# Transformer block: two gated FFNs around neighborhood and latent attention

A Trainium2 kernel in Tile, and a series of changes to it. Each change is traced through the code, then its result is given.

Every instruction is first recorded by `Plan` through engine proxies; `touch` derives dependencies from the column runs of `m32`, `memr`, `psum` and the DRAM tiles, and `issue` emits the operations in a computed order through `keep_in_program_order`. Tensors are hand-cut views of these few tiles, reused through `Ring` objects, and Tile adds the semaphores. Matrix products in `mm3` run in float32r with each operand split into a rounded high part and a remainder, three matmuls per product. The first FFN leaves its result in `h[n]` and `h1`; the mixer then runs four pairs of neighborhood heads and eight latent-attention heads, whose rotary part is formed by 64 rows of `Q` against 64 key rows. `w_out_a` and `w_out_b` project both halves back, add the residual from `h1` and prepare the input of the second FFN.

## The inputs

The reference program's inputs, by name, type and shape:

~~~text
x: float32 [1, 512, 1024]
ffn1_pre_g: float32 [1, 1024]
ffn1_w_gu: float32 [1, 1024, 5632]
ffn1_w_down: float32 [1, 2816, 1024]
ffn1_post_g: float32 [1, 1024]
mix_pre_g: float32 [1, 1024]
w_in: float32 [1, 1024, 1952]
na_rpb: float32 [1, 8, 15, 31]
mla_q_norm_g: float32 [1, 256]
mla_w_uq: float32 [1, 256, 768]
mla_kv_norm_g: float32 [1, 128]
mla_w_ukv: float32 [1, 128, 1024]
na_out_norm_g: float32 [1, 512]
mla_out_norm_g: float32 [1, 512]
w_out: float32 [1, 1024, 1024]
mix_post_g: float32 [1, 1024]
ffn2_pre_g: float32 [1, 1024]
ffn2_w_gu: float32 [1, 1024, 5632]
ffn2_w_down: float32 [1, 2816, 1024]
ffn2_post_g: float32 [1, 1024]
~~~

## The kernel

This version passes the check below. Parts that the changes do not touch are left out, as marked.

~~~python
import math
from bisect import bisect_left, bisect_right
from contextlib import ExitStack
from heapq import heapify, heappop, heappush
import numpy as np
import concourse.bass as bass
import concourse.tile as tile
from concourse import mybir
from concourse._compat import with_exitstack
F32 = mybir.dt.float32
F32R = mybir.dt.float32r
AF = mybir.ActivationFunctionType
ALU = mybir.AluOpType
AX = mybir.AxisListType
P = 128
D = 1024
S = 512
NT = S // P
KD = D // P
FF = 2816
NFC = FF // P
GW = 64
GR = 8
EPS = 1e-6
NH = 8
TAIL = 3
class Ring:
    def __init__(self, items):
        self.items = items
        self.i = 0
    def get(self):
        r = self.items[self.i % len(self.items)]
        self.i += 1
        return r
class Plan:
    ahead, margin = 250, 0
    TAIL = {"ACT": 95, "DVE": 75, "POOL": 45, "PE": 176}
    LAG = {"ACT": 60, "DVE": 50, "POOL": 85, "PE": 120, "SP": 60}
    def __init__(self, tc):
        self.tc, self.ops, self.maps, self.lead = tc, [], {}, 0
        nc = tc.nc
        self.engines = {"ACT": nc.scalar, "DVE": nc.vector, "POOL": nc.gpsimd, "PE": nc.tensor, "SP": nc.sync}
    def engine(self, name):
        plan = self
        class Engine:
            def __getattr__(self, op):
                return lambda *a, **k: plan.add(name, op, a, k)
        return Engine()
    @staticmethod
    def runs(x):
        name, ap = x.tensor.name, [list(d) for d in x.ap]
        kind = name.rsplit("_", 1)[0]
        if kind in ("h1", "h2", "gd0", "gd1"):
            n = math.prod(c for _, c in ap)
            return [((kind, 0), [(x.offset, x.offset + n)])]
        if kind not in ("m32", "memr", "psum"):
            return []
        pitch, parts = ap[0]
        p0, o = divmod(x.offset, pitch)
        runs = [(o, o + 1)]
        for step, c in sorted(ap[1:], key=lambda d: abs(d[0])):
            if step == 0 or c == 1:
                continue
            lo, hi = runs[0][0], runs[-1][1]
            if abs(step) <= hi - lo:
                a, b = (0, step * (c - 1))[:: 1 if step > 0 else -1]
                runs = [(lo + a, hi + b)]
            else:
                runs = sorted((a + step * i, b + step * i) for i in range(c) for a, b in runs)
        if kind == "psum":
            return [((kind, 0), sorted({(a // 512 * 512, (b + 511) // 512 * 512) for a, b in runs}))]
        halves = [i for i in range(2) if p0 < 64 * i + 64 and p0 + parts > 64 * i]
        return [((kind, i), runs) for i in halves]
    def touch(self, n, key, lo, hi, write, deps):
        starts, pieces = self.maps.setdefault(key, ([0], [(None, ())]))
        for x in (lo, hi):
            i = bisect_right(starts, x) - 1
# ... lines 78 to 80 left out
        for i in range(bisect_left(starts, lo), bisect_left(starts, hi)):
            w, readers = pieces[i]
            if w is not None and w != n:
                deps.add(w)
            if write:
                deps.update(r for r in readers if r != n)
                pieces[i] = (n, ())
            elif not readers or readers[-1] != n:
                pieces[i] = (w, readers + (n,))
    def add(self, eng, op, a, k):
        is_ap = lambda x: hasattr(x, "ap") and hasattr(x, "offset")
        outs = [x for x in (*a[:1], k.get("out"), k.get("accum_out")) if x is not None and is_ap(x)]
        ins = [x for x in (*a[1:], *(v for n, v in k.items() if n not in ("out", "accum_out"))) if is_ap(x)]
        n, deps = len(self.ops), set()
        for x in ins:
# ... lines 96 to 98 left out
        for x in outs:
            for key, runs in self.runs(x):
                for lo, hi in runs:
                    self.touch(n, key, lo, hi, True, deps)
        cols = max(math.prod(c for _, c in list(x.ap)[1:]) for x in outs[:1] + ins)
        kind = lambda x: x.tensor.name.rsplit("_", 1)[0]
        size = math.prod(c for _, c in list(outs[0].ap))
# ... lines 106 to 128 left out
    def place(self, prio, back):
# ... lines 130 to 141 left out
        while done < n:
# ... lines 143 to 187 left out
            for j in after[i]:
                same = ops[j][0] == e and not xfer
                est[j] = max(est[j], s + busy if same else end + (self.LAG[e] + ops[j][6] if back else self.LAG[ops[j][0]]))
                left[j] -= 1
                if not left[j]:
                    heappush(soon[ops[j][0]], (est[j], prio[j], j))
            self.span = max(free.values())
        return start
    def issue(self, rounds=6):
        n = len(self.ops)
        f = [[] for _ in range(n)]
        b = [list(o[4]) for o in self.ops]
        for j, d in enumerate(b):
            for i in d:
                f[i].append(j)
        self.after = f, b
        self.left = [len(x) for x in b], [len(x) for x in f]
        prio, best = list(range(n)), None
        for r in range(rounds):
            start = self.place(prio, 0)
            if best is None or self.span < best[0]:
                best = self.span, start
            late = self.place([-s for s in start], 1)
            prio = [p - o[9] for p, o in zip(late, self.ops)]
        for i in sorted(range(n), key=lambda i: (best[1][i], i)):
            eng, op, a, k = self.ops[i][:4]
            r = getattr(self.engines[eng], op)(*a, **k)
            self.tc.keep_in_program_order(r)
def r_(ap):
    return ap.bitcast(F32R)
@with_exitstack
def hybrid_block(ctx, tc, A, out):
    nc = tc.nc
    plan = Plan(tc)
    ACT, DVE, POOL, PE, SP = (plan.engine(e) for e in ("ACT", "DVE", "POOL", "PE", "SP"))
    NCOL, N32 = 53184, 14144
    sb = ctx.enter_context(tc.tile_pool(name="sb", bufs=1))
    pp = ctx.enter_context(tc.tile_pool(name="pp", bufs=1, space=bass.MemoryType.PSUM))
    dp = ctx.enter_context(tc.tile_pool(name="dp", bufs=1, space=bass.MemoryType.DRAM))
    m32 = sb.tile([P, N32], F32, name="m32")
    mem = sb.tile([P, NCOL - N32], F32R, name="memr").bitcast(F32)
    at = [0, 0]
    psum = pp.tile([P, 8 * 512], F32, name="psum")
    h1 = dp.tile([S, D], F32, name="h1")
    h2 = dp.tile([S, D], F32, name="h2")
    gd = [dp.tile([NFC * P, S], F32, name=f"gd{i}") for i in range(2)]
    def bank(i, n=512):
        return psum[:, i * 512 : i * 512 + n]
    def new(n):
        at[0] += n
        assert at[0] <= N32
        return m32[:, at[0] - n : at[0]]
    def newr(n):
        at[1] += n
        assert at[1] <= NCOL - N32
        return mem[:, at[1] - n : at[1]]
    ident = new(P)
    tokt = new(NT * 64).rearrange("p (n c) -> p n c", n=NT)
    gout = new(8)
    ones = new(2)
    ors = [new(8) for _ in range(2)]
    nhalf = new(1)
    zero = new(1)
    stat = Ring([new(8) for _ in range(24)])
    raws = Ring([new(1024) for _ in range(3)])
    his = Ring([newr(1024) for _ in range(4)])
    los = Ring([newr(1024) for _ in range(4)])
    big = new(5248)
    gbuf, scr = big[:, :2048], big[:, 2048:]
    def cut(n, k, o=0):
        return Ring([scr[:, o + i * n : o + (i + 1) * n] for i in range(k)])
    tmps = cut(1024, 3)
    sqr = scr[:, 2688:3200]
    bst = Ring([new(8) for _ in range(8)])
    gbs = Ring([gbuf[:, :1024], gbuf[:, 1024:]])
    hall = new(4096)
    h = [hall[:, n * 1024 : (n + 1) * 1024] for n in range(NT)]
    tbl = h[3][:, 512:]
    mask = h[2][:, 512:768]
    tts = [new(1024)]
    R0 = at[1]
    def reg(o, n):
        assert R0 + o + n <= NCOL - N32
        return mem[:, R0 + o : R0 + o + n]
    xb = [0, 4096]
    def xt(k, t0, t1):
        out = []
        for a in range(2):
            o = a * 2048 + k * 256
            if t1 <= 256 or t0 >= 256:
                out.append(reg(xb[t0 // 256] + o + t0 % 256, t1 - t0))
            else:
                v = reg(xb[0] + o, 256)
                out.append(bass.AP(tensor=v.tensor, offset=v.offset, ap=[v.ap[0], [xb[1] - xb[0], 2], [1, 256]]))
        return out
    DVE.memset(nhalf, -0.5)
    DVE.memset(ones, 1.0)
    DVE.memset(zero, 0.0)
    def load_g(name, n=1024):
        t = gbs.get()
        v = A[name]
        SP.dma_start(t[:, :n], bass.AP(tensor=v.tensor, offset=v.offset, ap=[[0, P], [1, n]]))
        return t
    def split(dst_hi, dst_lo, src, eng=DVE):
        ACT.copy(r_(dst_hi), src)
        n = src.shape[-1]
        for c in [slice(i, i + 512) for i in range(0, n, 512)] if eng is POOL else [slice(0, n)]:
            eng.tensor_tensor(r_(dst_lo[..., c]), src[..., c], dst_hi[..., c], ALU.subtract)
    def fetch(src, n=1024):
        raw = raws.get()[:, :n]
        SP.dma_start(raw, src)
        return raw
    def load_w(src, n=1024, eng=DVE, raw=None, to=None):
        raw = fetch(src, n) if raw is None else raw
        hi, lo = to or (his.get()[:, :n], los.get()[:, :n])
        split(hi, lo, raw, eng)
        return hi, lo
    def mm(ps, a, b, start, stop):
        return PE.matmul(ps, r_(a), r_(b), start=start, stop=stop, skip_group_check=True)
    def mm3(ps, a, b, start, stop):
        mm(ps, a[0], b[0], start, False)
        mm(ps, a[0], b[1], False, False)
        mm(ps, a[1], b[0], False, stop)
    def rstd(ms, st=stat):
        r = st.get()[:, 0:1]
        POOL.tensor_tensor(r, ms, nhalf, ALU.pow)
        return r
    def row_rms(src, scratch, scale, eps, st=stat):
        s = st.get()
        ACT.activation(scratch, src, AF.Square, scale=scale, accum_out=s[:, 0:1])
        DVE.tensor_scalar(s[:, 1:2], s[:, 0:1], eps, None, ALU.add)
        return rstd(s[:, 1:2], st)
    def norm(n, g, t=None, sq=None, st=stat):
        t = tmps.get() if t is None else t
        r = row_rms(h[n], t if sq is None else sq, 1.0 / 32, EPS, st)
        DVE.scalar_tensor_tensor(t, h[n], r, g, ALU.mult, ALU.mult)
        return t
    def put_xT(n, t, banks, raw=None):
        for hf in range(2):
            b = bank(banks[hf])
# ... lines 328 to 336 left out
            ]
            split(d[0], d[1], bv)
            if raw is not None:
                ACT.copy(raw[:, hf * 512 : hf * 512 + 512], b)
    def ffn(w_gu, w_dn, gpost, on_tile, L, first, resid, mid_tile=None, rs=None):
        direct, steps = L["direct"], L["steps"]
        gdr = gd[0 if rs is not None else 1].rearrange("(c p) t -> c p t", p=P)
        ws = {}
        def load_gu(c):
            for u in range(2):
                i = 2 * c + u
                hi, lo = load_w(w_gu[i], **L["own"].get(i, {}))
                ws[c, u] = (hi.rearrange("p (k j) -> p k j", k=KD), lo.rearrange("p (k j) -> p k j", k=KD))
# ... lines 350 to 374 left out
        A_ = {}
# ... lines 376 to 399 left out
        def winograd(c):
# ... lines 401 to 403 left out
            B = L["B"]
            def prod(ps, i, b):
                ah, al_ = A_[c][i]
                bh, bl = (v.rearrange("p (k t) -> p k t", k=4) for v in B[b])
                for k in range(4):
                    ks = slice(k * P, k * P + P)
                    mm3(ps, (ah[:, ks], al_[:, ks]), (bh[:, k, :], bl[:, k, :]), k == 0, k == 3)
# ... lines 411 to 420 left out
            G, U = gates.get(), ups.get()
# ... lines 422 to 435 left out
        def after(c):
            if 0 < c < direct - 1:
                load_gu(c + 1)
            for f in steps.get(c, ()):
                f()
            if c == direct - 1:
                operands(direct)
# ... lines 443 to 468 left out
        def load_gT(c):
            raw = half_g.get()
            SP.dma_start(raw, gdr[c])
            m = slots[c]
            gT[c] = (m[:, :512], m[:, 512:])
            split(m[:, :512], m[:, 512:], raw)
        half_g = Ring([gbuf[:, 1024:1536], gbuf[:, 1536:], tts[0][:, :512], tts[0][:, 512:]])
        def down(c, n, w, first, last, hfs=(0, 1)):
            t = slice(n * P, (n + 1) * P)
            for (a, b) in ((0, 0), (0, 1), (1, 0)):
                for hf in hfs:
                    mm(bank(at[n, hf]), gT[c][a][:, t], w[b][:, hf * 512 : hf * 512 + 512],
                       first and a + b == 0, last and a == 1)
# ... lines 482 to 517 left out
        def down_pairs():
            gs = Ring(range(4))
            W = {i: weight_operands(i, c0 + 2 * i) for i in range(4)}
# ... lines 521 to 525 left out
            def products(n, pairs, fresh):
                for i in pairs:
                    G = gate_operands(gs.get(), c0 + 2 * i, n)
                    for b, l, r in terms[:: -1 if i == n_pairs - 1 else 1]:
                        mm3(bank(b), G[l], W[i][r], b > 3 and fresh and i == 0, i == n_pairs - 1)
                    if n == 2 and 4 + i < n_pairs:
                        W[4 + i] = weight_operands(4 + i, c0 + 8 + 2 * i)
            def join(to, spare, last, back):
                p1, u2, u3 = spare
                ACT.copy(p1, bank(4))
# ... lines 536 to 611 left out
    def wino_steps(x, B, like):
        at = {"11": (0, 0), "21": (1, 0), "22": (1, 1), "T1": (0, 0), "T2": (1, 1), "T3": (0, 1), "T4": (1, 0)}
        def put(name):
            return lambda: split(like(B[name][0]), like(B[name][1]), x(*at[name]))
        def less(eng, a, b, out):
            return lambda: eng.tensor_tensor(x(*out), x(*a), x(*b), ALU.subtract)
        sums = {
            "T1": less(DVE, (0, 1), (0, 0), (0, 0)), "T3": less(DVE, (1, 1), (0, 1), (0, 1)),
            "T2": less(DVE, (1, 1), (0, 0), (1, 1)), "T4": less(DVE, (1, 0), (1, 1), (1, 0)),
        }
        return put, sums
    def tok_rows(v, n):
        return bass.AP(tensor=v.tensor, offset=v.offset + n * 16 * D, ap=[[D, 16], [GW * D, GR], [1, D]])
    def load_bias(i):
        v = A["rpb"]
        for c in range(16):
            src = bass.AP(tensor=v.tensor, offset=v.offset + i * 15 * 256 + 8 + c, ap=[[256, GR], [64, 32], [1, 32]])
            SP.dma_start(tts[i][GR * c : GR * c + GR, :], src)
# ... lines 630 to 640 left out
    def two(c, x, k0, k1):
        v, w = x[2 * c], x[2 * c + 1]
        return bass.AP(tensor=v.tensor, offset=v.offset + k0 * P,
                       ap=[v.ap[0], [w.offset - v.offset, 2], [1, (k1 - k0) * P]])
    def load_wx(c, k0, k1, eng=SP):
        eng.dma_start(two(c, wraw, k0, k1), A["ffn1_w_gu"][2 * c : 2 * c + 2].rearrange("u p c -> p u c")[:, :, k0 * P : k1 * P])
    def split_wx(c, k0, k1, eng=ACT):
        hi, lo, src = (two(c, x, k0, k1) for x in (his.items, los.items, wraw))
        if eng is ACT:
            ACT.copy(r_(hi), src)
        else:
            DVE.tensor_copy(r_(hi), src)
        DVE.tensor_tensor(r_(lo), src, hi, ALU.subtract)
    def load_xT(k0, k1):
        SP.dma_start(xall[:, k0:k1, :], A["xT"][k0:k1].rearrange("k p t -> p k t"))
    def split_xT(k):
        hi, lo = (
            bass.AP(tensor=v.tensor, offset=v.offset, ap=[v.ap[0], [xb[1] - xb[0], 2], [1, 256]])
            for v in (reg(xb[0] + a * 2048 + k * 256, 256) for a in range(2))
        )
        src = xraw[k].rearrange("p (a t) -> p a t", a=2)
        ACT.activation(r_(hi), src, AF.Copy, scale=gcol[:, k : k + 1])
        DVE.scalar_tensor_tensor(r_(lo), src, gcol[:, k : k + 1], hi, ALU.mult, ALU.subtract)
# ... lines 664 to 698 left out
    def all_rows(b, v, o):
        parts = reg(o, 512), reg(o + 512, 512)
        split(*parts, v)
        for i in range(2):
            mm(bank(b), oner, parts[i], i == 0, i == 1)
# ... lines 704 to 717 left out
    def load_wv():
        gm.append(load_g("mix_pre_g"))
        for u in range(4):
            o = 18432 + 2048 * u
            wv.append(load_w(A["w_v"][u], to=(reg(o, 1024), reg(o + 1024, 1024))))
    def mix_xT(n):
        put_xT(n, mixt[n], (2 * n, 2 * n + 1))
    def mid1(n):
        if n == 0:
            load_wv()
            load_bias(0)
        if n > 1:
            mix_xT(n - 2)
    def after1(n, t):
        mixt[n] = t
        SP.dma_start(h1[n * P : (n + 1) * P, :], h[n])
        mixt[n] = norm(n, gm[0], mixt[n], psum[:, 2 * n * 512 : (2 * n + 2) * 512])
    def pairs(spots):
        return {k: (reg(a, 1024), reg(b, 1024)) for k, (a, b) in spots.items()}
    his_los = mem[:, :7168]
    B1 = pairs({k: (8192 + 2048 * i, 9216 + 2048 * i) for i, k in enumerate(("11", "21", "22", "T1", "T2", "T3", "T4"))})
    def scale(k):
        return lambda: DVE.scalar_tensor_tensor(xraw[k], xraw[k], gcol[:, k : k + 1], rs, ALU.mult, ALU.mult)
    put, sums = wino_steps(lambda i, j: xall[:, 4 * i : 4 * i + 4, 256 * j : 256 * j + 256], B1,
# ... lines 742 to 756 left out
    scb, trb, pob, prb = Ring((0, 1)), Ring((2, 3)), Ring((4, 5)), Ring((6, 7))
    def nb():
        return prb.get()
    V = reg(8192, 4096).rearrange("p (n c) -> p n c", n=NT)
    def put_v(V, n, ps):
        v = V[:, n, :]
        f = lambda o, s: bass.AP(tensor=v.tensor, offset=v.offset + o, ap=[v.ap[0], [256, 4], [s, 2], [1, 64]])
        split(f(0, 192), f(64, 64), ps.rearrange("p (j e d) -> p j e d", j=4, e=2))
# ... lines 765 to 777 left out
    def qk_pair(j):
        m = reg(15360 + 3200 * (j % 2), 3200)
        t4 = [m[:, 1152 + i * 512 : 1664 + i * 512] for i in range(4)]
        qk[j] = [(m[:, 0:576], t4[0], t4[1]), (m[:, 576:1152], t4[2], t4[3])]
        for u in range(2):
            wh, wl = (a.rearrange("p (k c) -> p k c", k=KD) for a in load_w(A["w_qk"][2 * j + u]))
            ps = bank(nb())
            for k in range(KD):
                mm3(ps, (wh[:, k, :], wl[:, k, :]), xt(k, 0, S), k == 0, k == KD - 1)
            for e in range(2):
                q, kh, kl = qk[j][e]
                src = ps[e * 64 : e * 64 + 64, :]
                a, b = e * 64, 64 - e * 64
                if u == 0:
                    ACT.activation(r_(q[a : a + 64, :S]), src, AF.Copy, scale=-0.125)
                    DVE.scalar_tensor_tensor(r_(q[b : b + 64, :S]), src, -0.125, q[a : a + 64, :S], ALU.mult, ALU.subtract)
                    DVE.tensor_copy(r_(q[:, S:]), q[:, 0:64])
                else:
                    ACT.copy(r_(kh[a : a + 64]), src)
                    DVE.tensor_tensor(r_(kl[a : a + 64]), src, kh[a : a + 64], ALU.subtract)
                    ACT.copy(r_(kh[b : b + 64]), src)
                    POOL.tensor_copy(r_(kl[b : b + 64]), kl[a : a + 64])
    oT = {}
    oA = reg(26624, 4096)
    Q_AT = (7168, 5120, 18432, 19456, 20480, 4096, 6144, 25600)
    W_AT = ((12288, 12800, 13312, 13824), (7168, 7680, 21504, 22016), (18432, 18944, 22528, 23040), (23552, 24064, 15872, 17920))
    sqs = [h[0][:, 512:], tts[0][:, :512]]
    def put_o(j, ps, c0=0):
        m = oA[:, j * 1024 : (j + 1) * 1024] if j < 4 else reg(Q_AT[2 * j - 7], 1024)
        oT[j] = (m[:, :512], m[:, 512:])
# ... lines 808 to 812 left out
        def square(o):
            if g:
                POOL.tensor_tensor(o, ps, ps, ALU.mult)
            else:
                ACT.activation(o, ps, AF.Square)
# ... lines 818 to 824 left out
    def o_rstd(g, ns):
        b = bank(trb.get(), 8)
        w = 2 * len(ns)
        for i, v in enumerate((sqs[g], sqr)[: g + 1]):
            for n, t in enumerate(ns):
                PE.matmul(b[:, 2 * n : 2 * n + 2], v[:, t * P : (t + 1) * P], ones, start=i + n == 0,
                          stop=i == g, skip_group_check=True)
        s = stat.get()[:, :w]
        DVE.tensor_scalar(s, b[:, :w], 1.0 / 512, EPS, ALU.mult, ALU.add)
        r = ors[g][:, 2 * ns[0] : 2 * ns[0] + w]
        POOL.tensor_tensor(r, s, nhalf.to_broadcast([P, w]), ALU.pow)
        return ors[g][:, ::2]
    def by_column(l, k, o, outs):
        DVE.reciprocal(l[:, :k], l[:, :k])
        v = bass.AP(tensor=l.tensor, offset=l.offset, ap=[l.ap[0], [1, k], [0, 64]])
        POOL.tensor_copy(o.rearrange("p (k c) -> p k c", k=k), v)
        for n, out in enumerate(outs):
            PE.transpose(out, o[:, n * P : (n + 1) * P], ident)
    def na_bias(hd):
        tt = tts[hd // 4].rearrange("p (r j c) -> p r j c", r=GR, j=4)[:, :, hd % 4, :]
        tm = tmr.get()
        rev = tt[:, ::-1, ::-1].rearrange("p r c -> p c r")
        f = lambda x: x.rearrange("p (c r) -> p c r", r=GR)
        z = zero.to_broadcast([P, 16, GR])
        POOL.tensor_tensor(f(tm[:, :256]), f(mask), rev, ALU.subtract)
        for p, o in ((slice(0, 64), 0), (slice(64, P), 16)):
            POOL.tensor_tensor(f(tm[p, 256:]), z[p], rev[p, o : o + 16, :], ALU.subtract)
        return tm
    tmr = Ring([gbuf[:, 384 * i : 384 * i + 384] for i in range(3)])
    tms = {}
    def na_pair(j):
# ... lines 856 to 859 left out
        for e in range(2):
            hd = 2 * j + e
            for x in (hd, hd + 1):
                if x < NH and x not in tms:
                    tms[x] = na_bias(x)
            tm = tms[hd]
            q, kh, kl = heads[e]
            pt = pts.get()
            ph, pl = pt[:, :896], pt[:, 896:]
            for n in range(NT):
# ... lines 870 to 873 left out
                if n < 3:
                    for i, k in enumerate((kh, kl)):
                        mm(ps, qn, k[:, n * P : n * P + 256], i == 0, i == 1)
                    sc = half.get()
                    DVE.tensor_tensor_reduce(out=sc, in0=ps, in1=tm[:, :256], scale=1.0, scalar=3.0e38,
                                             op0=ALU.add, op1=ALU.min, accum_out=mn)
                else:
                    for i, k in enumerate((kh, kl)):
                        k = k.rearrange("p (m t) -> p m t", m=NT)[:, 0:NT:3, :]
                        mm(ps.rearrange("p (m t) -> p m t", m=2), qn, k, i == 0, i == 1)
                    sc = half.get()[:, :P]
                    for p, o in ((slice(0, 64), P), (slice(64, P), 0)):
                        DVE.tensor_tensor_reduce(out=sc[p], in0=ps[p, o : o + P], in1=tm[p, 256:], scale=1.0,
                                                 scalar=3.0e38, op0=ALU.add, op1=ALU.min, accum_out=mn[p])
                ACT.activation(sc, sc, AF.Exp, bias=mn, scale=-1.0, accum_out=l[:, 2 * n + e : 2 * n + e + 1])
                L = sc.shape[-1]
                bt = bank(trb.get(), L)
# ... lines 891 to 893 left out
                if n < 3:
                    split(ph[:, c : c + 256], pl[:, c : c + 256], bt)
                else:
                    f = lambda x: bass.AP(tensor=x.tensor, offset=x.offset + 832, ap=[x.ap[0], [-832, 2], [1, 64]])
                    split(f(ph), f(pl), bt.rearrange("p (m t) -> p m t", m=2))
            if e:
                o, r = gbuf[:, 1152:1664], bank(trb.get())
                v = r[:, 448:]
                v = bass.AP(tensor=v.tensor, offset=v.offset, ap=[v.ap[0], [-448, 2], [1, 64]])
                by_column(l, 8, o, [r[:, 64 + n * P : 192 + n * P] for n in range(3)] + [v])
                ACT.copy(o, r)
            for m in range(NT):
                c0, c1 = max(256 * m - 64, 0), min(256 * m + 192, 896)
                t0 = max(P * m - 64, 0)
                v = V[:, m, hd * P : (hd + 1) * P]
                for i, pr in enumerate((ph, pl)):
                    mm(po[e][:, t0 : t0 + c1 - c0], v, pr[:, c0:c1], m + i == 0, m == NT - 1 and i == 1)
            a, b = e * 64, 64 - e * 64
            ACT.copy(ov[a : a + 64], po[e][b : b + 64])
            DVE.tensor_tensor(ov[a : a + 64], po[e][a : a + 64], ov[a : a + 64], ALU.add)
        DVE.tensor_tensor(o, ov, o, ALU.mult)
        put_o(j, o)
    pts = Ring([reg(21760, 1792), reg(23552, 1792)])
    qk_pair(0)
    for hd in range(2):
        tms[hd] = na_bias(hd)
    load_bias(1)
    na_pair(0)
    qk_pair(1)
    na_pair(1)
    qk_pair(2)
    na_pair(2)
    qk_pair(3)
    SP.dma_start(tbl, A["tbl"])
    SP.dma_start(tokt.rearrange("p n c -> p (n c)"), A["tokt"])
    na_pair(3)
    rA = o_rstd(0, range(NT))
    gc = (gbuf[:, 1792:], h[2][:, 768:896])
    v = A["g_c"]
    for t, o in zip(gc, (0, 256)):
        SP.dma_start(t, bass.AP(tensor=v.tensor, offset=v.offset + o, ap=[[0, P], [1, t.shape[-1]]]))
    cb = [t[:, :512] for t in h]
    wc = [load_w(A["w_c"][u], 832) for u in range(4)]
    prep = Ring(list(range(6)))
    cT = reg(14336, 4096).rearrange("p (a b t) -> p a b t", a=2, b=4)
    cTh = [cT[:, 0, i, :] for i in range(4)]
    cTl = [cT[:, 1, i, :] for i in range(4)]
    def latent(n):
        ps = bank(nb(), 416)
        for k in range(KD):
            w = [a.rearrange("p (k c) -> p k c", k=2)[:, k % 2, :] for a in wc[k // 2]]
            mm3(ps, xt(k, n * P, (n + 1) * P), w, k == 0, k == KD - 1)
        s = stat.get()
        ACT.activation(cb[n][:, :256], ps[:, :256], AF.Square, scale=1.0 / 16, accum_out=s[:, 0:1])
        ACT.activation(cb[n][:, 256:384], ps[:, 256:384], AF.Square, scale=128.0 ** -0.5, accum_out=s[:, 1:2])
        DVE.tensor_scalar(s[:, 2:4], s[:, 0:2], EPS, None, ALU.add)
        r = stat.get()
        POOL.tensor_tensor(r[:, 0:2], s[:, 2:4], nhalf.to_broadcast([P, 2]), ALU.pow)
        r1, r2 = r[:, 0:1], r[:, 1:2]
        c = cb[n]
        DVE.scalar_tensor_tensor(c[:, 0:256], ps[:, 0:256], r1, gc[0], ALU.mult, ALU.mult)
        DVE.scalar_tensor_tensor(c[:, 256:384], ps[:, 256:384], r2, gc[1], ALU.mult, ALU.mult)
        tk = tokt[:, n, :]
        DVE.tensor_tensor(c[:, 384:416], ps[:, 384:416], tk[:, 0:32], ALU.mult)
        v = ps[:, 400:416]
        v = bass.AP(tensor=v.tensor, offset=v.offset, ap=[v.ap[0], [-16, 2], [1, 16]])
        DVE.tensor_tensor(c[:, 416:448].rearrange("p (a c) -> p a c", a=2), v,
                          tk[:, 32:64].rearrange("p (a c) -> p a c", a=2), ALU.mult)
        v = [bass.AP(tensor=x.tensor, offset=x.offset, ap=[x.ap[0], [0, 2], [1, 32]])
             for x in (c[:, 384:416], c[:, 416:448])]
        DVE.tensor_tensor(c[:, 448:512].rearrange("p (a c) -> p a c", a=2), v[0], v[1], ALU.add)
    def latent_T(n):
        b = bank(prep.get())
        for i in range(4):
            PE.transpose(b[:, i * P : (i + 1) * P], cb[n][:, i * P : (i + 1) * P], ident)
        t = slice(n * P, (n + 1) * P)
        split(cT[:, 0, :, t], cT[:, 1, :, t], b.rearrange("p (b t) -> p b t", b=4))
    for n in range(NT):
        latent(n)
    for n in range(NT):
        latent_T(n)
    raw = raws.get()
    for u in range(2):
        SP.dma_start(raw[:, 512 * u : 512 * u + 512].rearrange("p (h c) -> p h c", h=NH),
                          A["w_ukv"].rearrange("p (h u c) -> p h u c", u=2, h=NH)[:, :, u])
    w = load_w(None, raw=raw, to=(reg(12288, 1024), reg(13312, 1024)))
    wk, wv = ([x[:, o : o + 512] for x in w] for o in (0, 512))
    V2 = reg(0, 4096).rearrange("p (n c) -> p n c", n=NT)
    def latent_v(n):
        ps = bank(prep.get())
        t = slice(n * P, (n + 1) * P)
        mm3(ps, (cTh[2][:, t], cTl[2][:, t]), wv, True, True)
        put_v(V2, n, ps)
    for n in range(NT):
        latent_v(n)
    Q = {}
    wq = {}
    def q_weights(u):
        raw = raws.get()
        to, src = raw.rearrange("p (i c) -> p i c", i=8), A["w_uq"][u].rearrange("p (i c) -> p i c", i=8)
        for o, c0, c1 in ((0, 0, 96), (96, 80, 96), (112, 64, 80)):
            SP.dma_start(to[:, :, o : o + c1 - c0], src[:, :, c0:c1])
        wq[u] = [x.rearrange("p (k h c) -> p k h c", k=2, h=4) for x in load_w(None, raw=raw)]
    def q_head(hd):
        hi, lo = wq[hd // 4]
        i = hd % 4
        ps = bank(prep.get())
        for k in range(2):
            mm3(ps, (hi[:, k, i, :], lo[:, k, i, :]), (cTh[k], cTl[k]), k == 0, k == 1)
        q = reg(Q_AT[hd], 1024)
        Q[hd] = (q[:, :512], q[:, 512:])
        DVE.tensor_tensor(ps, ps, tbl, ALU.mult)
        split(q[:, :512], q[:, 512:], ps)
    q_weights(0)
    q_weights(1)
    for hd in range(NH):
        q_head(hd)
    kbuf = [(cTh[3], cTl[3])]
    for o in range(4):
        m = reg(21504 + 1024 * o, 1024)
        kbuf.append((m[:, :512], m[:, 512:]))
    kbuf += [(cTh[i], cTl[i]) for i in (0, 1, 2)]
    def rope_rows(hd):
        k = cT[64:128, :, 3, :]
        d = kbuf[hd][0][64:128, :]
        step = kbuf[hd][1].offset - kbuf[hd][0].offset
        o = r_(bass.AP(tensor=d.tensor, offset=d.offset, ap=[d.ap[0], [step, 2], [1, 512]]))
        POOL.dma_start(o, r_(k))
    def k_pair(j):
        ps = bank(prep.get())
        w = [a[:, j * P : (j + 1) * P] for a in wk]
        mm3(ps, w, (cTh[2], cTl[2]), True, True)
        for e in range(2):
            hd = 2 * j + e
            kh, kl = kbuf[hd]
            split(kh[0:64], kl[0:64], ps[e * 64 : e * 64 + 64, :])
    def mla_pair(j, hf):
        po = bank(pob.get())
        c0 = hf * 256
        o = osr.get()
        l = stat.get()
        for e in range(2):
            hd = 2 * j + e
            kt = kbuf[hd]
            qh, ql = Q[hd]
            pt = pts.get()
            ph, pl = (pt[:, a * 1024 : (a + 1) * 1024].rearrange("p (m t) -> p m t", m=NT) for a in range(2))
            for n in (2 * hf, 2 * hf + 1):
                t = slice(n * P, (n + 1) * P)
                ps = bank(scb.get())
                mm3(ps, (qh[:, t], ql[:, t]), kt, True, True)
                s = stat.get()
                DVE.tensor_reduce(s[:, 0:1], ps, AX.X, ALU.min)
                sc = half.get()
                i = 2 * (n % 2) + e
                ACT.activation(sc, ps, AF.Exp, bias=s[:, 0:1], scale=-1.0, accum_out=l[:, i : i + 1])
                bt = bank(trb.get())
                for m in range(NT):
                    PE.transpose(bt[:, m * P : (m + 1) * P], sc[:, m * P : (m + 1) * P], ident)
                t = slice(n % 2 * P, (n % 2 + 1) * P)
                split(ph[:, :, t], pl[:, :, t], bt.rearrange("p (m t) -> p m t", m=NT))
            pe = po[:, e * 256 : (e + 1) * 256]
            for m in range(NT):
                v = V2[:, m, hd * P : (hd + 1) * P]
                mm(pe, v, ph[:, m, :], e == 0 and m == 0, False)
                mm(pe, v, pl[:, m, :], False, m == NT - 1)
            a, b = e * 64, 64 - e * 64
            ACT.copy(o[a : a + 64], pe[b : b + 64])
            DVE.tensor_tensor(o[a : a + 64], pe[a : a + 64], o[a : a + 64], ALU.add)
        r = rowb.get()
        by_column(l, 4, tts[0][:, 512:768], [r[:, :P], r[:, P:]])
        DVE.tensor_tensor(o, r, o, ALU.mult)
        put_o(4 + j, o, c0)
    scb, trb, pob, prb = Ring((0, 1)), Ring((2, 3)), Ring((4,)), Ring((5, 6))
    rowb = Ring([bank(7)[:, :256], bank(7)[:, 256:]])
    pts = Ring([reg(8192, 2048), reg(10240, 2048)])
    half, osr = cut(512, 4), cut(256, 2, 2048)
    def w_out_a(n, hf):
        t, c = slice(n * P, (n + 1) * P), slice(hf * 512, hf * 512 + 512)
        ps = bank(nb())
        for j in range(4):
            oh, ol = oT[j]
            mm3(ps, (oh[:, t], ol[:, t]), (wa[j][0][:, c], wa[j][1][:, c]), j == 0, j == 3)
        ACT.activation(h[n][:, c], ps, AF.Copy, scale=rA[:, n : n + 1])
    def w_b(j):
        to = [reg(o, 512) for o in W_AT[j]]
        step = [b - a for a, b in zip(W_AT[j][::2], W_AT[j][1::2])]
        raw = fetch(A["w_out"][4 + j]).rearrange("p (a c) -> p a c", a=2)
        hi, lo = (bass.AP(tensor=x.tensor, offset=x.offset, ap=[x.ap[0], [d, 2], [1, 512]])
                  for x, d in zip(to[::2], step))
        split(hi, lo, raw, POOL)
        return to[:2], to[2:]
    def w_out_b(n, b0, hr, mg=None):
        t = slice(n * P, (n + 1) * P)
        mx = h[n]
        SP.dma_start(hr, h1[n * P : (n + 1) * P, :])
        ps = psum[:, b0 * 512 : b0 * 512 + 1024]
        for j in range(4):
            oh, ol = oT[4 + j]
            for hf in range(2):
                c = slice(hf * 512, hf * 512 + 512)
                mm3(ps[:, c], (oh[:, t], ol[:, t]), (wb[j][0][hf], wb[j][1][hf]), j == 0, j == 3)
        DVE.scalar_tensor_tensor(mx, ps, rB[:, n : n + 1], mx, ALU.mult, ALU.add)
        mg = mx if mg is None else mg
        if mg is not mx:
            DVE.tensor_tensor(mg, mx, gp, ALU.mult)
        sq = reg(14336, 1)
        sq = r_(bass.AP(tensor=sq.tensor, offset=sq.offset, ap=[sq.ap[0], [2048, 2], [1, 512]]))
        r = row_rms(mx.rearrange("p (a c) -> p a c", a=2), sq, 1.0 / 32, EPS, bst)
        if mg is mx:
            DVE.tensor_tensor(mg, mx, gp, ALU.mult)
        DVE.scalar_tensor_tensor(mx, mg, r, hr, ALU.mult, ALU.add)
        SP.dma_start(h2[n * P : (n + 1) * P, :], mx)
        r = row_rms(mx.rearrange("p (a c) -> p a c", a=2), sq, 1.0 / 32, EPS, bst)
        DVE.scalar_tensor_tensor(hr, mx, r, gn, ALU.mult, ALU.mult)
        put_xT(n, hr, (2, 3), mx)
    for hd in range(1, NH - 1):
        rope_rows(hd)
    for j in range(4):
        k_pair(j)
    rope_rows(NH - 1)
    wa = [load_w(A["w_out"][j], eng=POOL) for j in range(4)]
    gp, gn = load_g("mix_post_g"), load_g("ffn2_pre_g")
    wb = [w_b(0)]
    parts = [(n, hf) for n in (2, 3, 0, 1) for hf in range(2)]
    for i, (j, hf) in enumerate(((0, 1), (0, 0), (1, 1), (1, 0), (2, 1), (3, 1))):
        mla_pair(j, hf)
        for _ in range((2, 1, 1, 1, 2, 1)[i]):
            w_out_a(*parts.pop(0))
        if i == 1:
            wb.append(w_b(1))
        if i == 3:
            wb += [w_b(2), w_b(3)]
    rB = o_rstd(1, (2, 3))
    xb[1] = 26624
    mla_pair(2, 0)
    w_out_b(2, 5, raws.get())
    mla_pair(3, 0)
    w_out_b(3, 5, raws.get())
    ACT.activation(scr[:, 0:1], half.items[3][:, 0:1], AF.Silu)
    o_rstd(1, (0, 1))
    w_out_b(0, 5, tmps.get(), tmps.items[2])
    w_out_b(1, 0, tmps.get(), tmps.items[2])
    def after2(n, t):
        for hf in range(2):
            c = slice(hf * 512, hf * 512 + 512)
            SP.dma_start(tok_rows(out, n)[:, :, c], h[n][:, c])
    B2 = pairs({"11": (xb[0], xb[0] + 2048), "21": (xb[0] + 1024, xb[0] + 3072), "22": (xb[1] + 1024, xb[1] + 3072)}
               | {k: (4096 + 2048 * i, 5120 + 2048 * i) for i, k in enumerate(("T1", "T2", "T3", "T4"))})
    h4 = hall.rearrange("p (n k t) -> p n k t", n=NT, k=KD)
    put, sums = wino_steps(lambda i, j: h4[:, 2 * j : 2 * j + 2, 4 * i : 4 * i + 4, :], B2,
                           lambda v: v.rearrange("p (k n t) -> p n k t", k=4, n=2))
    steps2 = {1: [sums["T1"], sums["T3"], sums["T2"], put("T1"), sums["T4"]], 2: [put("T2"), put("T3"), put("T4")]}
    L2 = {
        "tmp": cut(1024, 3), "sums": (hall[:, :2048], gbuf),
        "sets": (reg(12288, 7168), reg(19456, 7168), his_los), "B": B2, "steps": steps2, "direct": 3,
        "own": {4: {"to": (reg(20480, 1024), reg(24576, 1024)), "eng": POOL}},
        "order": lambda c: c % 2,
        "pairs": (3, 8, 4), "w_at": (19456, 0, 7168, -8192),
        "g_at": ((14336, 15360), (16384, 17408), (26624, 27648), (28672, 29696)),
        "slots": (18432, 25600, 0, 1024), "w_last": 19456,
    }
    ffn(A["ffn2_w_gu"], A["ffn2_w_down"], "ffn2_post_g", after2, L2, (256, 0), lambda n: h2[n * P : (n + 1) * P, :])
    plan.issue()
def _tables():
    c = np.arange(S) // GR
    r = np.arange(S) % GR
    inv = (1.0 / (np.float32(10000.0) ** (np.arange(8, dtype=np.float32) / np.float32(8)))).astype(np.float32)
    ang = np.concatenate([r[:, None].astype(np.float32) * inv, c[:, None].astype(np.float32) * inv], -1)
    cos = np.cos(ang.astype(np.float64))
    sin = np.sin(ang.astype(np.float64))
    scale = -(96.0 ** -0.5)
    tbl = np.empty((P, S), np.float64)
    tbl[:64] = scale
    tbl[64:80] = tbl[80:96] = scale * cos.T
    tbl[96:112] = -scale * sin.T
    tbl[112:128] = scale * sin.T
    tok = np.concatenate([cos, cos, -sin, sin], -1).reshape(NT, P, 64).transpose(1, 0, 2)
    ci = np.arange(P) // GR
    kc = np.arange(32)
    bad = (kc[None] < ci[:, None]) | (kc[None] >= ci[:, None] + 16)
    m = np.repeat(np.where(bad, 1e30, 0.0), GR, axis=1)
    f = lambda a: np.ascontiguousarray(a, dtype=np.float32)
    return {"ident": f(np.eye(P)), "tbl": f(tbl), "tokt": f(tok.reshape(P, NT * 64)), "mask": f(m)}
def _layout(inputs):
    a = {k: np.asarray(v) for k, v in inputs.items()}
    x = a["x"].reshape(GR, GW, KD, P)
    d = {"x": a["x"].reshape(S, D), "xT": x.transpose(2, 3, 1, 0).reshape(KD, P, S)}
# ... lines 1182 to 1192 left out
    d["w_c"] = w[:, :, 1536:].reshape(4, 2, P, 416).transpose(0, 2, 1, 3).reshape(4, P, 832)
    rp = np.zeros((NH, 15, 64), np.float32)
    rp[:, :, 16:47] = a["na_rpb"][0][:, ::-1, ::-1]
    d["rpb"] = rp.reshape(2, 4, 15, 64).transpose(0, 2, 1, 3)
    d["g_c"] = np.concatenate([a["mla_q_norm_g"], a["mla_kv_norm_g"]], -1).reshape(1, 384)
    d["w_uq"] = a["mla_w_uq"].reshape(2, P, 2, 384).transpose(2, 1, 0, 3).reshape(2, P, 768)
    d["w_ukv"] = a["mla_w_ukv"].reshape(P, 1024)
    d["g_o"] = np.concatenate([a["na_out_norm_g"], a["mla_out_norm_g"]], -1).reshape(8, P).T
    d["w_out"] = a["w_out"].reshape(8, P, 1024)
    d.update(_tables())
    return {k: np.ascontiguousarray(v) for k, v in d.items()}
def kernel(**inputs):
    import concourse.bacc as bacc
# ... lines 1206 to 1208 left out
    for name, a in _layout(inputs).items():
        arrays["in_" + name] = a
        aps[name] = nc.dram_tensor("in_" + name, a.shape, mybir.dt.from_np(a.dtype), kind="ExternalInput").ap()
    out = nc.dram_tensor("out_0", (S, D), F32, kind="ExternalOutput").ap()
# ... lines 1213 to 1217 left out
~~~

## The check

Each version is built for the chip and then run in the instruction-level simulator with its race detector on. The run must end, and the outputs must be finite and agree with the reference within bounds. A version can fail by a data race (a PSUM bank conflict among them), a semaphore race, a deadlock, NaN or inf, wrong values, a read of memory that it has not written, or a refusal by the build. The simulator fills memory that was never written with NaN and refuses most reads of bytes that still belong to an earlier tile. Tile gives a tile its slot at its first write; tiles of one tag take their slots in the order in which the code first writes them, while other ready work may be reordered; a deadlock over slots is found when the kernel is built.

## Change 1, to the kernel above

~~~diff
--- before.py
+++ after.py
@@ -24,6 +24,7 @@
 EPS = 1e-6
 NH = 8
 TAIL = 3
+Q_SCALE = -(96.0 ** -0.5)
 class Ring:
     def __init__(self, items):
         self.items = items
@@ -262,7 +263,7 @@
     gbs = Ring([gbuf[:, :1024], gbuf[:, 1024:]])
     hall = new(4096)
     h = [hall[:, n * 1024 : (n + 1) * 1024] for n in range(NT)]
-    tbl = h[3][:, 512:]
+    cos4, sin4 = h[3][:, 512:], h[1][:, 512:]
     mask = h[2][:, 512:768]
     tts = [new(1024)]
     R0 = at[1]
@@ -924,9 +925,13 @@
     qk_pair(2)
     na_pair(2)
     qk_pair(3)
-    SP.dma_start(tbl, A["tbl"])
+    v = A["tbl"]
+    SP.dma_start(cos4, bass.AP(tensor=v.tensor, offset=v.offset + 64 * S, ap=[[0, 4], [S, 32], [1, S]]))
     SP.dma_start(tokt.rearrange("p n c -> p (n c)"), A["tokt"])
     na_pair(3)
+    for i in range(8):
+        o = (112, 96)[i % 2] * S
+        SP.dma_start(sin4[16 * i : 16 * i + 16], bass.AP(tensor=v.tensor, offset=v.offset + o, ap=[[S, 16], [1, S]]))
     rA = o_rstd(0, range(NT))
     gc = (gbuf[:, 1792:], h[2][:, 768:896])
     v = A["g_c"]
@@ -990,24 +995,39 @@
     wq = {}
     def q_weights(u):
         raw = raws.get()
-        to, src = raw.rearrange("p (i c) -> p i c", i=8), A["w_uq"][u].rearrange("p (i c) -> p i c", i=8)
-        for o, c0, c1 in ((0, 0, 96), (96, 80, 96), (112, 64, 80)):
-            SP.dma_start(to[:, :, o : o + c1 - c0], src[:, :, c0:c1])
-        wq[u] = [x.rearrange("p (k h c) -> p k h c", k=2, h=4) for x in load_w(None, raw=raw)]
-    def q_head(hd):
-        hi, lo = wq[hd // 4]
-        i = hd % 4
-        ps = bank(prep.get())
-        for k in range(2):
-            mm3(ps, (hi[:, k, i, :], lo[:, k, i, :]), (cTh[k], cTl[k]), k == 0, k == 1)
-        q = reg(Q_AT[hd], 1024)
-        Q[hd] = (q[:, :512], q[:, 512:])
-        DVE.tensor_tensor(ps, ps, tbl, ALU.mult)
-        split(q[:, :512], q[:, 512:], ps)
+        src = A["w_uq"][u].rearrange("p (i c) -> p i c", i=8)
+        for o, c0, c1 in ((0, 0, 64), (512, 64, 96)):
+            SP.dma_start(raw[:, o : o + 8 * (c1 - c0)].rearrange("p (i c) -> p i c", i=8), src[:, :, c0:c1])
+        wq[u] = load_w(None, 768, raw=raw[:, :768])
+    def q_heads(u):
+        for i in range(4):
+            q = reg(Q_AT[4 * u + i], 1024)
+            Q[4 * u + i] = (q[:, :512], q[:, 512:])
+        def product(o, step):
+            ps = bank(prep.get())
+            for k in range(2):
+                mm3(ps, [x[:, o + step * k : o + step * k + P] for x in wq[u]], (cTh[k], cTl[k]), k == 0, k == 1)
+            return ps
+        ps, p2 = product(512, P), bank(prep.get())
+        DVE.tensor_tensor(p2, ps, sin4, ALU.mult)
+        DVE.tensor_tensor(ps, ps, cos4, ALU.mult)
+        for a, x in enumerate((ps, p2)):
+            m = reg(8192 + 2048 * u + 1024 * a, 1024)
+            split(m[:, :512], m[:, 512:], x)
+            for i in range(4):
+                q = reg(Q_AT[4 * u + i], 1024)
+                SP.dma_start(q[64 + 32 * a : 96 + 32 * a], m[32 * i : 32 * i + 32])
+        for j in range(2):
+            ps = product(P * j, 256)
+            for e in range(2):
+                hi, lo = (x[0:64] for x in Q[4 * u + 2 * j + e])
+                x = ps[64 * e : 64 * e + 64]
+                ACT.activation(r_(hi), x, AF.Copy, scale=Q_SCALE)
+                DVE.scalar_tensor_tensor(r_(lo), x, Q_SCALE, hi, ALU.mult, ALU.subtract)
     q_weights(0)
     q_weights(1)
-    for hd in range(NH):
-        q_head(hd)
+    for u in range(2):
+        q_heads(u)
     kbuf = [(cTh[3], cTl[3])]
     for o in range(4):
         m = reg(21504 + 1024 * o, 1024)
@@ -1083,7 +1103,7 @@
                   for x, d in zip(to[::2], step))
         split(hi, lo, raw, POOL)
         return to[:2], to[2:]
-    def w_out_b(n, b0, hr, mg=None):
+    def w_out_b(n, b0, hr):
         t = slice(n * P, (n + 1) * P)
         mx = h[n]
         SP.dma_start(hr, h1[n * P : (n + 1) * P, :])
@@ -1094,15 +1114,11 @@
                 c = slice(hf * 512, hf * 512 + 512)
                 mm3(ps[:, c], (oh[:, t], ol[:, t]), (wb[j][0][hf], wb[j][1][hf]), j == 0, j == 3)
         DVE.scalar_tensor_tensor(mx, ps, rB[:, n : n + 1], mx, ALU.mult, ALU.add)
-        mg = mx if mg is None else mg
-        if mg is not mx:
-            DVE.tensor_tensor(mg, mx, gp, ALU.mult)
         sq = reg(14336, 1)
         sq = r_(bass.AP(tensor=sq.tensor, offset=sq.offset, ap=[sq.ap[0], [2048, 2], [1, 512]]))
         r = row_rms(mx.rearrange("p (a c) -> p a c", a=2), sq, 1.0 / 32, EPS, bst)
-        if mg is mx:
-            DVE.tensor_tensor(mg, mx, gp, ALU.mult)
-        DVE.scalar_tensor_tensor(mx, mg, r, hr, ALU.mult, ALU.add)
+        DVE.tensor_tensor(mx, mx, gp, ALU.mult)
+        DVE.scalar_tensor_tensor(mx, mx, r, hr, ALU.mult, ALU.add)
         SP.dma_start(h2[n * P : (n + 1) * P, :], mx)
         r = row_rms(mx.rearrange("p (a c) -> p a c", a=2), sq, 1.0 / 32, EPS, bst)
         DVE.scalar_tensor_tensor(hr, mx, r, gn, ALU.mult, ALU.mult)
@@ -1132,8 +1148,8 @@
     w_out_b(3, 5, raws.get())
     ACT.activation(scr[:, 0:1], half.items[3][:, 0:1], AF.Silu)
     o_rstd(1, (0, 1))
-    w_out_b(0, 5, tmps.get(), tmps.items[2])
-    w_out_b(1, 0, tmps.get(), tmps.items[2])
+    w_out_b(0, 5, tmps.get())
+    w_out_b(1, 0, tmps.get())
     def after2(n, t):
         for hf in range(2):
             c = slice(hf * 512, hf * 512 + 512)
~~~

The change builds the Q heads in `q_heads` from shared rope products scaled by `cos4` and `sin4`, moved into place by DMA, and drops `mg` from `w_out_b`. Two things are to be checked: whether the `SP.dma_start` copies into `q` leave operands that the `r_` matmuls accept, and whether each 16-row group of `Q` rows 96:128 meets its matching rotated key rows in `kbuf`.

`split` writes both halves of `m` through `r_`. The copies go from `m[32 * i : 32 * i + 32]` to `q[64 + 32 * a : 96 + 32 * a]`, float32 views of `memr` on both sides. Nothing is cast, so the SP queue may issue them; the Trainium skill's page "DMA: Bandwidth & Descriptors" reserves casts for GpSimd. The rounded bytes arrive unchanged for `mm3`, and this place holds.

`product(512, P)` gives each head 32 rows, x1 on the first 16 and x2 on the rest. `sin4` takes `tbl` rows 112:128 (scale·sin) for even `i` and rows 96:112 (−scale·sin) for odd `i`. With `a` = 1, `Q` rows 96:112 become scale·x1·sin and rows 112:128 become −scale·x2·sin.

The rotated score needs x1·sin against key half k2 and −x2·sin against k1. `latent` still writes the sum through `[0, 2]` views, so columns 448:480 and 480:512 are both k1, k2. After the transpose, key rows 96:112 hold k1 and rows 112:128 hold k2. Every head multiplies x1·sin by k1 and −x2·sin by k2, so the scores and the output are wrong.

Verdict: it gives wrong values.

Result: the version gave wrong values.

~~~text
output 0 (1, 512, 1024): relative error 1.545e-01 (under 2e-2 is asked for); farthest at (0, 493, 712): -2.0820226669311523 for 0.05964457988739014
~~~

## Change 2, to the kernel above

~~~diff
--- before.py
+++ after.py
@@ -1100,9 +1100,8 @@
         sq = reg(14336, 1)
         sq = r_(bass.AP(tensor=sq.tensor, offset=sq.offset, ap=[sq.ap[0], [2048, 2], [1, 512]]))
         r = row_rms(mx.rearrange("p (a c) -> p a c", a=2), sq, 1.0 / 32, EPS, bst)
-        if mg is mx:
-            DVE.tensor_tensor(mg, mx, gp, ALU.mult)
-        DVE.scalar_tensor_tensor(mx, mg, r, hr, ALU.mult, ALU.add)
+        DVE.tensor_tensor(mx, mx, gp, ALU.mult)
+        DVE.scalar_tensor_tensor(mx, mx, r, hr, ALU.mult, ALU.add)
         SP.dma_start(h2[n * P : (n + 1) * P, :], mx)
         r = row_rms(mx.rearrange("p (a c) -> p a c", a=2), sq, 1.0 / 32, EPS, bst)
         DVE.scalar_tensor_tensor(hr, mx, r, gn, ALU.mult, ALU.mult)
~~~

The change makes every `w_out_b` call multiply `mx` by `gp` in place after the first `row_rms` and form the residual sum from `mx` instead of `mg`. Two things are to be checked: whether `gp` enters `mx` exactly once, after `row_rms` has read it, for all four tiles, and whether the remaining early write of `mg` into `tmps.items[2]` touches no live data.

For tiles 2 and 3 the default gives `mg = mx`, so the test `mg is not mx` is false and the early product is skipped. For tiles 0 and 1 that product reads `mx` and writes only `mg`. On all four tiles `row_rms` then squares `mx` on ACT, and `DVE.tensor_tensor(mx, mx, gp, ALU.mult)` follows. `touch` lists the square among the readers of those columns, so the in-place write depends on it. The sum is `mx` times gp, times `r`, plus `hr`: gp enters once, and the product equals what `mg` held before.

`tmps.items[2]` is `scr[:, 2048:3072]`. It overlaps `osr` at 2048:2560 and `sqr` at 2688:3072. The last `mla_pair` and `o_rstd(1, (0, 1))` are recorded before `w_out_b(0, ...)`, so the store becomes a later writer of those columns. The passing kernel makes this same store at the same point and needs it apart from `hr`, since it reads both in one sum. Only a reader of `mg` goes away, so no live data is newly exposed.

Verdict: it passes the check.

Result: the version passed the check.

## Change 3, on top of change 2

~~~diff
--- before.py
+++ after.py
@@ -945,8 +945,9 @@
             mm3(ps, xt(k, n * P, (n + 1) * P), w, k == 0, k == KD - 1)
         s = stat.get()
         ACT.activation(cb[n][:, :256], ps[:, :256], AF.Square, scale=1.0 / 16, accum_out=s[:, 0:1])
-        ACT.activation(cb[n][:, 256:384], ps[:, 256:384], AF.Square, scale=128.0 ** -0.5, accum_out=s[:, 1:2])
-        DVE.tensor_scalar(s[:, 2:4], s[:, 0:2], EPS, None, ALU.add)
+        ACT.activation(cb[n][:, 256:384], ps[:, 256:384], AF.Square, accum_out=s[:, 1:2])
+        DVE.tensor_scalar(s[:, 2:3], s[:, 0:1], EPS, None, ALU.add)
+        DVE.tensor_scalar(s[:, 3:4], s[:, 1:2], 1.0 / 128, EPS, ALU.mult, ALU.add)
         r = stat.get()
         POOL.tensor_tensor(r[:, 0:2], s[:, 2:4], nhalf.to_broadcast([P, 2]), ALU.pow)
         r1, r2 = r[:, 0:1], r[:, 1:2]
@@ -962,16 +963,16 @@
         v = [bass.AP(tensor=x.tensor, offset=x.offset, ap=[x.ap[0], [0, 2], [1, 32]])
              for x in (c[:, 384:416], c[:, 416:448])]
         DVE.tensor_tensor(c[:, 448:512].rearrange("p (a c) -> p a c", a=2), v[0], v[1], ALU.add)
-    def latent_T(n):
-        b = bank(prep.get())
+    prep = Ring(list(range(6)))
+    cT = reg(14336, 4096).rearrange("p (a b t) -> p a b t", a=2, b=4)
+    cTh = [cT[:, 0, i, :] for i in range(4)]
+    cTl = [cT[:, 1, i, :] for i in range(4)]
+    for n in range(NT):
+        b = bank(nb())
         for i in range(4):
             PE.transpose(b[:, i * P : (i + 1) * P], cb[n][:, i * P : (i + 1) * P], ident)
         t = slice(n * P, (n + 1) * P)
         split(cT[:, 0, :, t], cT[:, 1, :, t], b.rearrange("p (b t) -> p b t", b=4))
-    for n in range(NT):
-        latent(n)
-    for n in range(NT):
-        latent_T(n)
     raw = raws.get()
     for u in range(2):
         SP.dma_start(raw[:, 512 * u : 512 * u + 512].rearrange("p (h c) -> p h c", h=NH),
@@ -1083,7 +1084,7 @@
                   for x, d in zip(to[::2], step))
         split(hi, lo, raw, POOL)
         return to[:2], to[2:]
-    def w_out_b(n, b0, hr, mg=None):
+    def w_out_b(n, b0, hr):
         t = slice(n * P, (n + 1) * P)
         mx = h[n]
         SP.dma_start(hr, h1[n * P : (n + 1) * P, :])
@@ -1094,9 +1095,6 @@
                 c = slice(hf * 512, hf * 512 + 512)
                 mm3(ps[:, c], (oh[:, t], ol[:, t]), (wb[j][0][hf], wb[j][1][hf]), j == 0, j == 3)
         DVE.scalar_tensor_tensor(mx, ps, rB[:, n : n + 1], mx, ALU.mult, ALU.add)
-        mg = mx if mg is None else mg
-        if mg is not mx:
-            DVE.tensor_tensor(mg, mx, gp, ALU.mult)
         sq = reg(14336, 1)
         sq = r_(bass.AP(tensor=sq.tensor, offset=sq.offset, ap=[sq.ap[0], [2048, 2], [1, 512]]))
         r = row_rms(mx.rearrange("p (a c) -> p a c", a=2), sq, 1.0 / 32, EPS, bst)
@@ -1131,8 +1129,8 @@
     w_out_b(3, 5, raws.get())
     ACT.activation(scr[:, 0:1], half.items[3][:, 0:1], AF.Silu)
     o_rstd(1, (0, 1))
-    w_out_b(0, 5, tmps.get(), tmps.items[2])
-    w_out_b(1, 0, tmps.get(), tmps.items[2])
+    w_out_b(0, 5, tmps.get())
+    w_out_b(1, 0, tmps.get())
     def after2(n, t):
         for hf in range(2):
             c = slice(hf * 512, hf * 512 + 512)
~~~

The change moves the 1/128 factor of the second latent norm into a `DVE.tensor_scalar`, replaces the `latent` and `latent_T` loops with one inline transpose loop, and drops `mg` from `w_out_b`. Two things are to be checked: whether `s[:, 3:4]` holds the mean square plus `EPS`, and whether `cb[n]` holds the normalised latents of tile `n` when `PE.transpose` reads it.

In the text of `latent`, the ACT square now accumulates the plain sum of 128 squares into `s[:, 1:2]`. `DVE.tensor_scalar(s[:, 3:4], s[:, 1:2], 1.0 / 128, EPS, ALU.mult, ALU.add)` turns it into the mean plus `EPS`, while `s[:, 2:3]` keeps the old form for the first 256 columns. As written, the formula holds.

The writes of `cb[n]` stand inside `def latent(n)`. The diff deletes the loop whose body is `latent(n)`, and the code from that definition to `plan.issue()` is printed whole with no other call. The body is therefore never recorded. The new loop starts with `PE.transpose` on `cb[n][:, i * P : (i + 1) * P]`, and `cb[n]` is `h[n][:, :512]`.

`after1` stores `h[n]` to `h1`, so these columns hold the first FFN's result or what a later stage wrote over it, not latents. All four blocks of `cT` receive them. `q_head` reads blocks 0 and 1, `latent_v` and `k_pair` block 2, and `rope_rows` block 3. Queries, keys and values of all eight latent heads come from the wrong data, so the output is wrong.

Verdict: it gives wrong values.

Result: the version gave wrong values.

~~~text
output 0 (1, 512, 1024): relative error 8.000e-01 (under 2e-2 is asked for); farthest at (0, 391, 971): -7.638763427734375 for 2.420562505722046
~~~

## Change 4, on top of change 2

This one passes the check and is taken as given; later changes start from it.

~~~diff
--- before.py
+++ after.py
@@ -1083,7 +1083,7 @@
                   for x, d in zip(to[::2], step))
         split(hi, lo, raw, POOL)
         return to[:2], to[2:]
-    def w_out_b(n, b0, hr, mg=None):
+    def w_out_b(n, b0, hr):
         t = slice(n * P, (n + 1) * P)
         mx = h[n]
         SP.dma_start(hr, h1[n * P : (n + 1) * P, :])
@@ -1094,9 +1094,6 @@
                 c = slice(hf * 512, hf * 512 + 512)
                 mm3(ps[:, c], (oh[:, t], ol[:, t]), (wb[j][0][hf], wb[j][1][hf]), j == 0, j == 3)
         DVE.scalar_tensor_tensor(mx, ps, rB[:, n : n + 1], mx, ALU.mult, ALU.add)
-        mg = mx if mg is None else mg
-        if mg is not mx:
-            DVE.tensor_tensor(mg, mx, gp, ALU.mult)
         sq = reg(14336, 1)
         sq = r_(bass.AP(tensor=sq.tensor, offset=sq.offset, ap=[sq.ap[0], [2048, 2], [1, 512]]))
         r = row_rms(mx.rearrange("p (a c) -> p a c", a=2), sq, 1.0 / 32, EPS, bst)
@@ -1131,8 +1128,8 @@
     w_out_b(3, 5, raws.get())
     ACT.activation(scr[:, 0:1], half.items[3][:, 0:1], AF.Silu)
     o_rstd(1, (0, 1))
-    w_out_b(0, 5, tmps.get(), tmps.items[2])
-    w_out_b(1, 0, tmps.get(), tmps.items[2])
+    w_out_b(0, 5, tmps.get())
+    w_out_b(1, 0, tmps.get())
     def after2(n, t):
         for hf in range(2):
             c = slice(hf * 512, hf * 512 + 512)
~~~

## Change 5, on top of change 4

~~~diff
--- before.py
+++ after.py
@@ -959,9 +959,10 @@
         v = bass.AP(tensor=v.tensor, offset=v.offset, ap=[v.ap[0], [-16, 2], [1, 16]])
         DVE.tensor_tensor(c[:, 416:448].rearrange("p (a c) -> p a c", a=2), v,
                           tk[:, 32:64].rearrange("p (a c) -> p a c", a=2), ALU.mult)
-        v = [bass.AP(tensor=x.tensor, offset=x.offset, ap=[x.ap[0], [0, 2], [1, 32]])
-             for x in (c[:, 384:416], c[:, 416:448])]
-        DVE.tensor_tensor(c[:, 448:512].rearrange("p (a c) -> p a c", a=2), v[0], v[1], ALU.add)
+        DVE.tensor_tensor(c[:, 448:480], c[:, 384:416], c[:, 416:448], ALU.add)
+        v = c[:, 496:512]
+        v = bass.AP(tensor=v.tensor, offset=v.offset, ap=[v.ap[0], [-16, 2], [1, 16]])
+        DVE.tensor_copy(v, c[:, 448:480].rearrange("p (a c) -> p a c", a=2))
     def latent_T(n):
         b = bank(prep.get())
         for i in range(4):
~~~

The change writes the rotated key sum once to `c[:, 448:480]` and fills `c[:, 480:512]` by a `DVE.tensor_copy` through a view with step -16 between halves. Two things are to be checked: whether `Plan.runs` records that view as columns 480:512, and whether the order of the halves there matches the `Q` rows 96:128 that `q_weights` and `tbl` produce.

The view starts at column 496 with dims `[-16, 2], [1, 16]`. `runs` takes the step of 1 first and gets 496:512. For the step of -16 the pair `(0, -16)` is reversed to (-16, 0), and 16 is not above the run's length, so the run becomes 480:512. The source `c[:, 448:480]` is the range just written by the sum. Both ranges are tracked correctly, and the copy is ordered behind the sum.

The copy's first destination block is 496:512 and receives 448:464, the first rotated key half k1; the second is 480:496 and receives k2. `latent_T` puts column 384 + p on row p of block 3, so key rows 64:96 hold k1, k2 while rows 96:112 hold k2 and rows 112:128 hold k1.

`q_weights` loads weight columns 80:96 (x2) at 96 and 64:80 (x1) at 112. `tbl` holds −scale·sin and scale·sin there, so `Q` rows 96:112 are −scale·x2·sin and rows 112:128 scale·x1·sin. These must meet k1 and k2 respectively, but meet k2 and k1. Every latent head's sine terms are crossed, and the output values are wrong.

Verdict: it gives wrong values.

Result: the version gave wrong values.

~~~text
output 0 (1, 512, 1024): relative error 1.545e-01 (under 2e-2 is asked for); farthest at (0, 493, 712): -2.082022190093994 for 0.05964457988739014
~~~
